# A change to a kernel

A Trainium2 kernel in raw Bass. Each change is traced through the code before it is run; then its result is given, and at the end why.

## The inputs

From the reference program:

~~~python
D_MODEL = 1024
BATCH = 1
SEQ = 1024
DEPTH = 1
CHUNK = 64
QUERY_BLOCK = 128
FOX_HEAD_DIM = 64
N_FOX_HEADS = (D_MODEL // 2) // FOX_HEAD_DIM
D_FOX = N_FOX_HEADS * FOX_HEAD_DIM
GDN_HEAD_DIM = 128
N_GDN_HEADS = (D_MODEL // 2) // GDN_HEAD_DIM
D_GDN = N_GDN_HEADS * GDN_HEAD_DIM
D_MIX = D_FOX + D_GDN
CONV_K = 4
D_FF = 4 * D_MODEL
EPS = 1e-6
PROJ_SIZES = (D_FOX, D_FOX, D_FOX, N_FOX_HEADS, D_GDN, D_GDN, D_GDN, N_GDN_HEADS, N_GDN_HEADS, D_GDN)
D_PROJ = sum(PROJ_SIZES)
kernel_name = "fox_gdn_hymba_sandwich_block"
_drawn_inputs = setup_inputs
def setup_inputs(seed: int = 0) -> dict:
    key = jax.random.key(seed)
    ks = jax.random.split(key, 16)
    f32 = jnp.float32
    def gain(k, n):
        return 1.0 + 0.1 * jax.random.normal(k, (n,), f32)
    x = jax.random.normal(ks[0], (BATCH, SEQ, D_MODEL), f32)
    pre_mix_norm = gain(ks[1], D_MODEL)
    w_in = jax.random.normal(ks[2], (D_MODEL, D_PROJ), f32) * D_MODEL ** -0.5
    fox_f_bias = 3.0 + 0.5 * jax.random.normal(ks[3], (N_FOX_HEADS,), f32)
    fox_out_norm = gain(ks[4], FOX_HEAD_DIM)
    gdn_conv_w = jax.random.normal(ks[5], (CONV_K, 3 * D_GDN), f32) * CONV_K ** -0.5
    gdn_a_log = jnp.log(jax.random.uniform(ks[6], (N_GDN_HEADS,), f32, 1.0, 16.0))
    dt = jnp.exp(jax.random.uniform(ks[7], (N_GDN_HEADS,), f32, np.log(1e-3), np.log(1e-1)))
    gdn_dt_bias = dt + jnp.log(-jnp.expm1(-dt))
    gdn_out_norm = gain(ks[8], GDN_HEAD_DIM)
    w_out = jax.random.normal(ks[9], (D_MIX, D_MODEL), f32) * D_MIX ** -0.5
    post_mix_norm = gain(ks[10], D_MODEL)
    pre_mlp_norm = gain(ks[11], D_MODEL)
    w_up = jax.random.normal(ks[12], (D_MODEL, D_FF), f32) * D_MODEL ** -0.5
    w_down = jax.random.normal(ks[13], (D_FF, D_MODEL), f32) * D_FF ** -0.5
    post_mlp_norm = gain(ks[14], D_MODEL)
    return {"x": x, "pre_mix_norm": pre_mix_norm, "w_in": w_in, "fox_f_bias": fox_f_bias,
            "fox_out_norm": fox_out_norm, "gdn_conv_w": gdn_conv_w, "gdn_a_log": gdn_a_log,
            "gdn_dt_bias": gdn_dt_bias, "gdn_out_norm": gdn_out_norm, "w_out": w_out,
            "post_mix_norm": post_mix_norm, "pre_mlp_norm": pre_mlp_norm, "w_up": w_up,
            "w_down": w_down, "post_mlp_norm": post_mlp_norm}
def setup_inputs(seed=0):
    import zlib
    import numpy as np
    out = dict(_drawn_inputs(seed))
    spreads = {}
    factors = {}
    for name, (base, spread) in spreads.items():
        noise = np.random.default_rng([zlib.crc32(name.encode()), seed]).standard_normal(out[name].shape)
        drawn = base * np.exp(spread * noise) if base else spread * noise
        out[name] = __import__('jax').numpy.asarray(drawn.astype(out[name].dtype))
    for name, factor in factors.items():
        out[name] = (out[name] * factor).astype(out[name].dtype)
    return out
~~~

## The kernel

This version passes the check below. Parts that the changes do not touch are left out, as marked.

~~~python
from contextlib import ExitStack
import itertools
import concourse.bass as bass
from concourse import mybir
F32 = mybir.dt.float32
F32R = mybir.dt.float32r
BF16 = mybir.dt.bfloat16
ALU = mybir.AluOpType
ACT = mybir.ActivationFunctionType
AX_X = mybir.AxisListType.X
P = 128
SEQ = 1024
D = 1024
KT = D // P
NT = SEQ // P
HALF = SEQ // 2
# ... lines 17 to 40 left out
PAIR_KINDS = [("FV", 0), ("GZ", 0), ("GQ", 0), ("FQ", 0), ("GK", 0), ("FK", 0), ("GV", 0),
# ... lines 42 to 50 left out
HT = NT // 2
# ... lines 52 to 66 left out
FOX_CHUNKS = [(i, c) for i, (_, _, qb) in enumerate(FOX_TILES) for c in range(qb // 4 + 1)]
# ... lines 68 to 124 left out
def list_fox():
    for i, (_, _, qb) in enumerate(FOX_TILES):
# ... lines 127 to 214 left out
def sp_times(item, start, wire):
# ... lines 216 to 221 left out
    held, busy = {"fox": (3.2, 4.9), "g": (0.5, 2.2)}.get(item[1], (0.5, 1.12))
    wire = max(start + 2.3, wire) + busy
    return start + held, wire + 0.2, wire
def times_of(engine, item):
    if engine == "sp":
        held, lands, _ = sp_times(item, 0.0, 0.0)
# ... lines 228 to 241 left out
def fill_follows(p, what, g, lev):
    before = [reader((p, w, g, l)) for w, l in {
        "X": [("TX", lev - 1)] * (lev > BASE), "TX": [("X", lev), ("XR", lev - 1)],
        "XR": [] if lev < BASE else [("TX", lev)] if lev < LEVELS - 1 else [("X", lev), ("XR", lev - 1)],
        "W": [("XR", LEVELS - 1), ("k", 0)], "U": [("XR", LEVELS - 1), ("v", 0)]}.get(what, [])]
    if what in ("fv", "z", "k", "q", "v"):
        before.append(("sp", "load", what, p))
    elif what in ("N", "A"):
        before += [("sp", "load", w, p) for w in ("k", "q")[:1 if what == "N" else 2]]
    elif (what, lev) in (("X", BASE), ("XR", BASE - 1)):
# ... lines 252 to 265 left out
        before = FOX_CHUNKS[max(m - 2, 0)]
        return [("act", "exp", n)] + [("pe", "turn") + FOX_CHUNKS[m - 1]] * (m >= 1) + [(copied_by(*before), "copy") + before] * (m >= 2)
    if kind == "pv":
        before = [(copied_by(n, c), "copy", n, c), reader((FOX_TILES[n][0], "fv", 1, 0))]
# ... lines 270 to 272 left out
    before = [reader((n, w, c // HT, 0)) for w in "UA"] + [("pool", "qd", n), ("pool", "kd", (n, "k", 1, 0))]
# ... lines 274 to 276 left out
def act_follows(kind, n=None, c=0):
    if kind == "square":
        p, what, g, _ = n
# ... lines 280 to 284 left out
        before = norms_before("gdn", p - 2, 1) if what == "z" else last_state(p - 2) if what == "W" else []
# ... lines 286 to 301 left out
        before = divmod(NCHUNK * n + c - 1, NCHUNK)
# ... lines 303 to 312 left out
def dve_follows(kind, n, c=0):
    if kind in ("mean", "scale", "kb"):
        p, what, g, _ = n
# ... lines 316 to 324 left out
        before = [fill(*n)]
        if what == "v":
            before += [("pool", "power", (p, "k", g, 0))] + [fill(p - 1, "U", g, 0)] * (p >= 1)
        elif what in ("N", "A"):
# ... lines 329 to 341 left out
        before = FOX_TILES[n - 2][2] // 4
# ... lines 343 to 370 left out
def sp_follows(kind, what, n=0):
# ... lines 372 to 382 left out
    return [fill(n - 1, what, 1, 0)] + [fill(n - 1, w, 1, 0) for w in {"k": "NA", "q": "A"}.get(what, "")] + [("pool", "qd", n - 1)] * (what == "q")
# ... lines 384 to 390 left out
    after, way = {key: [] for key in before}, {}
# ... lines 392 to 424 left out
def plan():
    order = {engine: [item for item, _ in BEGUN[engine]] for engine in ENGINES}
    done = {(engine,) + item: t for engine in ENGINES for item, t in BEGUN[engine]}
    keys = [(engine,) + item for engine in ENGINES for item in ITEMS[engine] if (engine,) + item not in done]
    before = {key: follows(key) for key in keys}
# ... lines 430 to 447 left out
    while open_keys:
        read = {bank: FREE_FROM["act"] * (bank > 3) if key is None else done[bank_reader(key)] for bank, key in holder.items() if key is None or bank_reader(key) in done}
        bank = min(read, key=read.get) if read else None
# ... lines 451 to 490 left out
TAIL = numbered(TAILS)
MEAN = numbered([item[1] for item in ORDER["dve"] if item[0] == "tail_mean"])
NORM_SUM = numbered_of("dve", "mean")
K_SCALE = numbered_of("dve", "scale")
FOX_RR = numbered([tail for tail in MEAN if tail[0] == "fox"])
NORMS = [item[1:] for item in ORDER["dve"] if item[0] == "tail_norm"]
NORM = numbered(NORMS)
# ... lines 498 to 503 stand in the diff
    return (6, 7, 5, 4, 3) if f < IN_PRE else (1, 6, 7, 5, 2, 4, 3)
IN_SPLIT_ORDER, IN_UP_ORDER = list(IN_BEFORE), list(IN_BEFORE)
for _f in range(NPAIR):
    IN_SPLIT_ORDER += [(_f, i) for i in in_turns(_f)]
    IN_UP_ORDER += [(_f, i) for i in ((1, 6, 5, 7, 2, 4, 3) if _f == NPAIR - 1 else in_turns(_f))]
IN_UP, IN_SPLIT = numbered(IN_UP_ORDER), numbered(IN_SPLIT_ORDER)
def in_ring_of(f, i):
    if (f, i) in IN_BEFORE:
        return ("A", "X", "B", "A")[IN_BEFORE.index((f, i))]
    return {1: "A", 2: "B"}.get(i, i)
IN_RING_BEFORE, _user = {}, {}
for _n in IN_SPLIT_ORDER:
    IN_RING_BEFORE[_n] = _user.get(in_ring_of(*_n))
    _user[in_ring_of(*_n)] = _n
def in_splits_after(f, i):
    if f + 1 == NPAIR:
        return ()
    count, target = IN_SPLIT[(0, 3)], 0
    for g in range(f + 1):
        for j in in_turns(g):
            count = max(count, target)
            target = IN_SPLIT[(g + 1, j)] if (g + 1, j) not in IN_BEFORE else 0
            if (g, j) == (f, i):
                return IN_SPLIT_ORDER[count:max(count, target)]
# ... lines 528 to 540 left out
def build(nc, x, pre_mix_norm, w_in, fox_f_bias, fox_out_norm, gdn_conv_w, gdn_a_log,
# ... lines 542 to 548 left out
    with ExitStack() as ctx:
        def sem(name):
            return ctx.enter_context(nc.semaphore(name))
        ps = ctx.enter_context(nc.psum_tensor("ps", [P, 8 * 512], F32))
        def banks(first, count=1):
            return ps[:, first * 512:(first + count) * 512]
        def placed(name, at, shape, dt=F32):
            return nc.alloc_sbuf_tensor_at(name, shape, dt, offset=at)
        HK = KT // 2
# ... lines 558 to 573 left out
        x_ss = placed("x_ss", 146208, [P, NT])
# ... lines 575 to 580 left out
        x_in = [placed(f"x_in{s}", at, [P, D]) for s, at in enumerate((212928, 217024, 221120, 225216, 196544, 200640))]
        x_n = [placed(f"x_n{s}", 127232 + 4096 * s, [P, D]) for s in range(2)]
        x_sq = placed("x_sq", 135424, [P, D])
        pre_row = placed("pre_row", 139520, [P, D])
        gate_w = placed("gate_w", 163776, [P, KT, P])
        gate_w_hi = placed("gate_w_hi", 204736, [P, KT, P], F32R)
        gate_w_lo = placed("gate_w_lo", 208832, [P, KT, P], F32R)
        gate_y = placed("gate_y", 131328, [P, SEQ])
# ... lines 589 to 594 stand in the diff
        i_b22 = placed("i_b22", 94336, [P, HK, HALF])
        i_t1 = placed("i_t1", 102528, [P, HK, HALF])
        i_t3 = placed("i_t3", 110720, [P, HK, HALF])
        I_BT_AT = {6: 147392, 7: 163776, 5: 180160, 4: 196544, 3: 212928}
        i_bt_hi = {i: placed(f"i_bt_hi{i}", at, [P, HK, HALF], F32R) for i, at in I_BT_AT.items()}
        i_bt_lo = {i: placed(f"i_bt_lo{i}", at + 8192, [P, HK, HALF], F32R) for i, at in I_BT_AT.items()}
        i_bt_raw = {6: i_raw[:, 0:HK, :], 7: i_t3[:, :, :], 5: i_t1[:, :, :], 4: i_raw[:, HK:KT, :], 3: i_b22[:, :, :]}
        i_top = [placed(f"i_top{s}", 20608 + 4096 * s, [P, KT, P]) for s in range(2)]
# ... lines 603 to 669 left out
        gate_ps = banks(6, 2)
        turned_ps = banks(4)
        scan_ps, fox_s = banks(0), banks(4, 2)
        def fox_t(n):
            return banks(BANK[("pe", "turn") + FOX_CHUNKS[n]])
        def fox_o(i):
            return banks(BANK[("pe", "pv", i, 0)])
        def late_scan(h, c):
            return banks(BANK[("pe", "scan_o", h, c)])
        def bank(f):
            return banks(BANK[("pe", "fill", FILLS[f])])
# ... lines 681 to 686 left out
        def tokens(n):
            return slice(HALO + n * HALF, HALO + (n + 1) * HALF)
# ... lines 689 to 705 left out
        gate_w_loaded = sem("gate_w_loaded")
        group_loaded = [sem(f"group_loaded{s}") for s in range(18)]
        x_square = sem("x_square")
# ... lines 709 to 711 left out
        x_turned = sem("x_turned")
        x_hi = sem("x_hi")
        x_raw = sem("x_raw")
        x_lo = sem("x_lo")
# ... lines 716 to 720 left out
        gate_w_hi_ready = sem("gate_w_hi_ready")
# ... lines 722 to 760 left out
        v_new_ready = sem("v_new_ready")
        state_ready = sem("state_ready")
        o_read = sem("o_read")
        late_out = sem("late_out")
        k_hi_ready = sem("k_hi_ready")
        k_lo_ready = sem("k_lo_ready")
        q_hi_ready = sem("q_hi_ready")
        q_ready = sem("q_ready")
# ... lines 769 to 774 stand in the diff
        fox_read = sem("fox_read")
        gdn_square_done = sem("gdn_square_done")
        rr_ready = sem("rr_ready")
        norm_sum = sem("norm_sum")
        scale_step = sem("scale_step")
        tail_mean = sem("tail_mean")
        tail_power = sem("tail_power")
        z_normed = sem("z_normed")
# ... lines 783 to 793 left out
        BT_PARTS = (slice(0, 3 * P), slice(3 * P, 4 * P), slice(0, 4 * P))
        POST_ORDER = []
        for _f in range(NPAIR):
            if _f >= 1 and not pair_is_conv(_f - 1) and PAIR_KINDS[_f - 1][0] in ("GZ", "FQ"):
                POST_ORDER.append((_f - 1, 0))
            if _f >= 2 and pair_is_conv(_f - 2):
                POST_ORDER.append((_f - 2, 1))
            if _f >= 1 and not pair_is_conv(_f - 1) and PAIR_KINDS[_f - 1][0] in ("GZ", "FQ"):
                POST_ORDER.append((_f - 1, 1))
            if _f >= 1 and pair_is_conv(_f - 1):
                POST_ORDER.append((_f - 1, 0))
# ... lines 805 to 811 stand in the diff
            return 4 * f + I_S_ORDER.index(i) + 1
        def i_weights(f, i):
            top, bot = i_top[f % 2], i_bot[f % 2]
            if i == 1:
                return top[:, 0:HK, :]
            if i == 2:
                return top[:, HK:KT, :]
            if i == 4:
# ... lines 820 to 946 left out
        def mixed_banks(t):
            return banks(6, 2) if t == 1 else fox_s
        def m_high(t):
            return m_hi[t % 2] if t else m_first
        def out_banks(t):
            return banks(2 * (t % 2), 2)
# ... lines 953 to 961 left out
        UP, SPLIT = numbered(UP_ORDER), numbered(SPLIT_ORDER)
        def ring_of(f, i):
            if (f, i) in BEFORE:
                return ("A", "X", "B")[BEFORE.index((f, i)) % 3]
            return {1: "A", 2: "B"}.get(i, i)
        RING_BEFORE = {}
        ring_user = {}
        for n in SPLIT_ORDER:
            RING_BEFORE[n] = ring_user.get(ring_of(*n))
            ring_user[ring_of(*n)] = n
        def splits_after(f, i):
            if f + 1 == FP:
                return ()
            count, target = SPLIT[(0, 3)], 0
            for g in range(f + 1):
                for j in up_turns(g):
                    count = max(count, target)
                    target = SPLIT[(g + 1, j)] if (g + 1, j) not in BEFORE else 0
                    if (g, j) == (f, i):
                        return SPLIT_ORDER[count:max(count, target)]
# ... lines 982 to 989 left out
        def c_bank(f, which):
            return banks(4 * (f % 2) + "abcd".index(which))
# ... lines 992 to 1021 left out
        def d_bank(p, m):
            return banks(4 * SET_OF[p] + m)
        def wd_wait(eng, quadrant, kf):
            j = [q == quadrant and a <= kf < b for q, a, b in WD_GROUPS].index(True)
            eng.wait_ge(group_loaded[j], 32 if j < 2 * NT else 16)
# ... lines 1027 to 1044 left out
        def _(sp):
            def load_x(t):
                if t >= 6:
                    sp.wait_ge(x_normed, t - 5)
                sp.dma_start(x_in[t % 6][:, :], x[t * P:(t + 1) * P, :]).then_inc(group_loaded[t], 16)
# ... lines 1050 to 1066 left out
            sp.dma_start(gate_w[:, :, ROW_CUM:ROW_CUM + FOX_HEADS], w_in_k[:, :, FF:FF + FOX_HEADS]).then_inc(gate_w_loaded, 16)
            sp.dma_start(gate_w[:, :, ROW_BETA:ROW_BETA + GDN_HEADS], w_in_k[:, :, GB:GB + GDN_HEADS]).then_inc(gate_w_loaded, 16)
            sp.dma_start(gate_w[:, :, ROW_G:ROW_G + GDN_HEADS], w_in_k[:, :, GA:GA + GDN_HEADS]).then_inc(gate_w_loaded, 16)
# ... lines 1070 to 1098 left out
            def load_c(kind, h):
                if h >= 1:
                    for what in {"k": "kNA", "q": "qA"}.get(kind, kind):
# ... lines 1102 to 1143 left out
            def load_w_out(c):
# ... lines 1145 to 1149 left out
                sp.dma_start(w_out_raw[c % 7][:, :, :], w_out_k[:, :, c * P:(c + 1) * P]).then_inc(group_loaded[NT + c], 16)
# ... lines 1151 to 1187 left out
            def load_lanes(p):
                for g in range(2):
                    sp.wait_ge(dve_prep, DVE_PREP[("read", (p, "N", g, 0))])
                for b in range(NBLOCK):
                    rows = slice(BLOCK * b, BLOCK * (b + 1))
# ... lines 1193 to 1196 left out
            def store_lanes(p):
# ... lines 1198 to 1205 left out
                for b in range(NBLOCK):
                    rows = slice(BLOCK * b, BLOCK * (b + 1))
# ... lines 1208 to 1272 left out
            def store_act(f, i):
                tile = {4: c22[f % 2], 2: c21[f % 2], 1: c11[f % 3]}.get(i)
# ... lines 1275 to 1297 left out
            def load_wd(j):
# ... lines 1299 to 1306 left out
                sp.dma_start(wd[quadrant][:, a:b, :], w_down[(FP * r + a) * P:(FP * r + b) * P, c * HALF:(c + 1) * HALF]
                             .rearrange("(k p) n -> p k n", p=P)).then_inc(group_loaded[j], 16)
# ... lines 1309 to 1333 left out
                        sp.wait_ge(xn_stored[s], 16 * HT)
                    sp.dma_start(xn_top[:, :, :], xn_dram[0:HALF, :].rearrange("(t p) d -> p t d", p=P)).then_inc(late_loaded, 16)
                    sp.dma_start(xn_bot[:, :, :], xn_dram[HALF:SEQ, :].rearrange("(t p) d -> p t d", p=P)).then_inc(late_loaded, 16)
            for n in range(NT):
                t = final_tile(n)
                src = c_top[:, t, :] if t < HT else c_bot[:, t - HT, :]
                sp.wait_ge(final_ready, n + 1)
                sp.dma_start(out[t * P:(t + 1) * P, :], src).then_inc(stored, 16)
# ... lines 1342 to 1357 stand in the diff
                if IN_RING_BEFORE[n] is not None:
                    act.wait_ge(i_done, IN_UP[IN_RING_BEFORE[n]])
                elif r == 7:
                    act.wait_ge(x_turned, NT)
                elif r == 5:
                    act.wait_ge(x_bt_lo, I_BT[(6, 1)])
                elif r in (4, 3):
                    act.wait_ge(x_bt_lo, I_BT[(4, 2)])
                nc.scalar.activation(i_ring_hi[r][:, :, :], i_weights(f, i), ACT.Copy).then_inc(i_hi_ready, 1)
            def bt_hi_part(i, part):
# ... lines 1368 to 1373 left out
                elif i == 7:
                    act.wait_ge(x_lo, HT + tiles)
                else:
                    act.wait_ge(x_raw, HT + tiles)
# ... lines 1378 to 1381 left out
                nc.scalar.activation(i_bt_hi[i][:, :, cols], i_bt_raw[i][:, :, cols], ACT.Copy).then_inc(x_bt_hi, 1)
            def p1_out(f):
                after(act, f, 1)
                if f >= 3:
                    act.wait_ge(i_step, in_c(f - 3, "u2"))
                elif f == 2:
                    act.wait_ge(gate_dve, 4)
                    act.wait_ge(gate_act, 5)
                nc.scalar.activation(i_p1[f % 3][:, :], i_bank(f, "a"), ACT.Copy).then_inc(i_p1_copied, 1)
# ... lines 1391 to 1398 left out
            def c11_out(f):
                after(act, f, 2)
                side_free(f)
                nc.scalar.activation(o_top[f % 2][:, tokens(0)], i_bank(f, "a"), ACT.Copy).then_inc(i_c11_copied, 1)
            def tap0(f, s):
# ... lines 1404 to 1415 left out
                nc.scalar.activation(conv_y[s][:, :], side(f, s)[:, 0:SEQ], ACT.Copy, scale=conv_tap(f, s, 0)).then_inc(tap0_done, 1)
            def post(f, s):
                kind, _ = PAIR_KINDS[f]
                if pair_is_conv(f):
                    act.wait_ge(conv_step, conv_count(f, len(CONV_OPS) // 2 * (s + 1)))
                    nc.scalar.activation(conv_y[s][:, :], conv_y[s][:, :], ACT.Silu).then_inc(post_done, 1)
                    return
                act.wait_ge(i_step, in_c(f, "c12"))
                act.wait_ge(i_c11_copied, f + 1)
                tile = side(f, s)[:, HALO:HALO + SEQ]
                if kind == "GZ":
# ... lines 1427 to 1455 stand in the diff
                for i in (6, 7):
                    bt_hi_part(i, part)
            i_hi(0, 6)
            i_hi(0, 7)
            c11_out(0)
            c11_out(1)
            bt_hi_part(4, 2)
            i_hi(0, 5)
# ... lines 1464 to 1469 left out
            i_hi(0, 4)
            i_hi(0, 3)
# ... lines 1472 to 1487 left out
            def k_hi(n):
# ... lines 1489 to 1493 left out
                nc.scalar.activation(k_parts(n)[:, :], kk_raw[:, :], ACT.Copy).then_inc(k_hi_ready, 1)
# ... lines 1495 to 1506 left out
            def square(name):
                p, what, g, _ = name
# ... lines 1509 to 1511 left out
                if what == "k":
                    if p >= 1:
                        act.wait_ge(pool_prep, POOL_PREP[("kd", (p - 1, "k", g, 0))])
                    nc.scalar.activation(kn[:, g, :, :], bank4(FILL[name] - 1), ACT.Square).then_inc(act_prep, 1)
# ... lines 1516 to 1518 left out
                nc.scalar.activation(q_sq[:, :, :], bank4(FILL[name] - 1), ACT.Square).then_inc(act_prep, 1)
            def read(name):
                p, what, g, _ = name
                s, four = p % 2, slice(4 * g, 4 * g + 4)
                if what == "mask":
                    act.wait_ge(filled, FILL[name])
                    for i, tile in enumerate(level_masks()):
                        done = nc.scalar.activation(tile, bank4(FILL[name] - 1)[:, i, :], ACT.Copy)
                    done.then_inc(act_prep, 1)
                    return
                dst = {"fv": v_tok[s][:, four, :], "z": z_tok[s][:, four, :],
                       "XR": r_inv[:, g, :, :], "W": w_all[s][:, four, :]}.get(what)
# ... lines 1531 to 1535 left out
                if what == "X":
                    half = bank(FILL[name] - 1)[HB:, 0:4 * HB].rearrange("p (t d) -> p t d", t=4)
                    nc.scalar.activation(xb[HB:, g, :, 0:HB], half, ACT.Copy).then_inc(act_prep, 1)
# ... lines 1539 to 1541 left out
                nc.scalar.activation(dst, bank4(FILL[name] - 1), ACT.Copy).then_inc(act_prep, 1)
            def p_chunk(i, c):
# ... lines 1544 to 1548 left out
                nc.scalar.activation(probs_t[n % 2][:, 0:nb, :], fox_t(n)[:, 0:nb * P].rearrange("p (t d) -> p t d", t=nb), ACT.Copy).then_inc(pt_copied[n % 2], 1)
            def queries(i):
# ... lines 1551 to 1557 left out
                nc.scalar.activation(q_hi[i % 2][:, :], q2[n % 2][:, qb * P:(qb + 1) * P], ACT.Copy).then_inc(q_hi_ready, 1)
            def fox_exps(i):
# ... lines 1560 to 1564 left out
                nc.scalar.activation(probs[i % 2][:, 0:nk], probs[i % 2][:, 0:nk], ACT.Exp, bias=row_min[:, i % 2:i % 2 + 1], scale=-1.0,
                                     accum_out=row_sum[:, n % 2, qb:qb + 1]).then_inc(fox_exp, 1)
            def fox_out(i):
# ... lines 1568 to 1574 left out
                nc.scalar.activation(mixed_fox(qb // HT, h)[:, qb % HT, hh * FOX_DIM:(hh + 1) * FOX_DIM], fox_o(i)[:, 0:FOX_DIM], ACT.Copy)
                if i >= 1:
                    act.wait_ge(fox_read, i)
                nc.scalar.activation(sq_fox[:, :], fox_o(i)[:, 0:FOX_DIM], ACT.Square, accum_out=fox_ss[:, hh, qb:qb + 1]).then_inc(fox_read, 1)
            def o_out(h, c):
# ... lines 1580 to 1586 left out
                nc.scalar.activation(mixed_gdn(c // HT, h)[:, c % HT, :], src, ACT.Copy).then_inc(o_read, 1)
            def gdn_square(h, c):
# ... lines 1589 to 1594 left out
                nc.scalar.activation(sq_gdn[:, :], mixed_gdn(c // HT, h)[:, c % HT, :], ACT.Square,
                                     accum_out=gdn_ss[:, c:c + 1]).then_inc(gdn_square_done, 1)
            def w_hi_part(c):
                act.wait_ge(group_loaded[NT + c], 16)
# ... lines 1599 to 1601 left out
                nc.scalar.activation(big_hi[:, :, c * P:(c + 1) * P], w_out_raw[c % 7][:, :, :], ACT.Copy).then_inc(w_out_hi, 1)
            def m_hi_part(t):
# ... lines 1604 to 1608 left out
                nc.scalar.activation(m_high(t)[:, :, :], mixed_banks(t).rearrange("p (k m) -> p k m", k=KT), ACT.Copy).then_inc(m_hi_ready, 1)
            heads = iter(ORDER["act"])
            def take(count):
                for item in itertools.islice(heads, count):
# ... lines 1613 to 1639 left out
            for f in range(NPAIR):
                for n, i in enumerate(in_turns(f)):
                    if i == 1:
                        p1_out(f)
                    elif i == 2:
                        c11_out(f)
                    for g, j in in_splits_after(f, i):
                        i_hi(g, j)
# ... lines 1648 to 1655 left out
                    if f == NPAIR - 1:
                        take({1: 1, 3: 4, 6: 1}.get(n, 0))
# ... lines 1658 to 1670 left out
            def out_square(t):
# ... lines 1672 to 1674 left out
                nc.scalar.activation(y_buf[t % 2][:, :], out_banks(t), ACT.Square, accum_out=o_ss[:, t:t + 1]).then_inc(o_square, 1)
            def x_new_square(t):
                act.wait_ge(x_new_ready, t + 1)
                nc.scalar.activation(y_buf[t % 2][:, :], x_t[t % 2][:, :], ACT.Square, accum_out=o_ss[:, NT + t:NT + t + 1]).then_inc(o_square, 1)
            def h2_out(t):
                act.wait_ge(h2_turned, t + 1)
                if t < HT:
                    cols = slice(t * P, (t + 1) * P)
                    turned = banks(6, 2).rearrange("p (k m) -> p k m", k=KT)
                    nc.scalar.activation(ba_hi[:, :, cols], turned, ACT.Copy).then_inc(h2_hi_ready, 1)
                    nc.scalar.activation(h_raw[:, :, cols], turned, ACT.Copy).then_inc(h2_raw_ready, 1)
                else:
                    cols = slice((t - HT) * P, (t - HT + 1) * P)
                    nc.scalar.activation(h_b22[:, :, cols], banks(7).rearrange("p (k m) -> p k m", k=HK), ACT.Copy).then_inc(h2_raw_ready, 1)
            def up_hi(f, i):
# ... lines 1690 to 1707 left out
                nc.scalar.activation(ring_hi[r][:, :, :], up_weights(f, i), ACT.Copy).then_inc(u_hi_ready, 1)
            def bt_hi_part(i, part):
                begin, tiles = BT_PIECES[(i, part)]
                cols = slice(begin * P, tiles * P)
# ... lines 1712 to 1725 left out
                nc.scalar.activation(bt_hi[i][:, :, cols], bt_raw[i][:, :, cols], ACT.Copy).then_inc(bt_hi_ready, 1)
            def first_bank(f):
                return banks((0, 4, 5)[f]) if f < NPRE else c_bank(f, "a")
            def p1_out(f):
                act.wait_ge(up_done, UP[(f, 1)])
                if f >= 3:
                    act.wait_ge(c_step, c_count(f - 3, "u2"))
                elif f == 2:
                    act.wait_ge(xn_stored[0], 16 * HT)
                    act.wait_ge(h2_normed, NT - 1)
                nc.scalar.activation(p1_buf[f % 3][:, :], first_bank(f), ACT.Copy).then_inc(p1_copied, 1)
            def c11_out(f):
# ... lines 1738 to 1747 left out
                nc.scalar.activation(c11[f % 3][:, :], c11[f % 3][:, :], ACT.Square).then_inc(c11_ready, 1)
# ... lines 1749 to 1760 left out
            p1_out(0)
            up_hi(2, 1)
            x_new_square(NT - 1)
            p1_out(1)
# ... lines 1765 to 1768 left out
            p1_out(2)
# ... lines 1770 to 1782 left out
            for f in range(FP):
                for i in up_turns(f):
                    if i == 1:
                        p1_out(f)
# ... lines 1787 to 1790 left out
            def d_hi(n):
# ... lines 1792 to 1805 left out
                nc.scalar.activation(da_hi[s][:, :], a_raw[n % 4][:, :], ACT.Copy).then_inc(d_hi_ready, 1)
                wait_moving(act, n)
                nc.scalar.activation(db_hi[s][:, :], d_moving(n), ACT.Copy).then_inc(d_hi_ready, 1)
            def p1_twice(m):
# ... lines 1810 to 1815 left out
                nc.scalar.activation(banks(4 + m), banks(m), ACT.Copy).then_inc(evac_act, 1)
            def c11_block(m):
                act.wait_ge(d_done, 2 * FP)
                nc.scalar.activation(c_top[:, m, 0:HALF], banks(m), ACT.Copy).then_inc(evac_act, 1)
            def u_block(m):
# ... lines 1821 to 1823 left out
                nc.scalar.activation(c_bot[:, m, HALF:D], banks(4 + m), ACT.Copy).then_inc(evac_act, 1)
            def v_block(m):
                act.wait_ge(d_done, 4 * FP)
                nc.scalar.activation(c_bot[:, m, 0:HALF], banks(m), ACT.Copy).then_inc(evac_act, 1)
            def u_back(m):
                act.wait_ge(evac_act, E_V + m + 1)
                nc.scalar.activation(banks(m), c_bot[:, m, HALF:D], ACT.Copy).then_inc(evac_act, 1)
            def bottom_square(m):
# ... lines 1832 to 1834 left out
                nc.scalar.activation(sq_buf[:, :], c_bot[:, m, :], ACT.Square, accum_out=o_ss[:, 2 * NT + m:2 * NT + m + 1]).then_inc(o_square, 1)
            def top_left_square(m):
# ... lines 1837 to 1839 left out
                nc.scalar.activation(sq_buf[:, 0:HALF], c_top[:, m, 0:HALF], ACT.Square, accum_out=top_ss[:, m:m + 1]).then_inc(top_sum, 1)
            def top_right_square(m):
# ... lines 1842 to 1846 left out
                nc.scalar.activation(sq_buf[:, 0:HALF], banks(4 + m), ACT.Square, accum_out=o_ss[:, n:n + 1]).then_inc(o_square, 1)
# ... lines 1848 to 1864 left out
                elif p == 6 and 9 <= k < 9 + HT:
                    top_left_square(k - 9)
            for m in range(HT):
                top_right_square(m)
        @block.vector
        def _(dve):
            def x_out(t):
                turned = x_banks(t).rearrange("p (k m) -> p k m", k=KT)
# ... lines 1873 to 1883 stand in the diff
            def i_lo(f, i):
                r = in_ring_of(f, i)
                dve.wait_ge(i_hi_ready, IN_SPLIT[(f, i)])
                nc.vector.tensor_tensor(i_ring_lo[r][:, :, :], i_weights(f, i), i_ring_hi[r][:, :, :].bitcast(F32), ALU.subtract).then_inc(i_lo_ready, 1)
            def bt_lo_part(i, part):
                cols = BT_PARTS[part]
                dve.wait_ge(x_bt_hi, I_BT[(i, part)])
# ... lines 1891 to 1901 stand in the diff
                    dve.wait_ge(x_turned, t - 1)
# ... lines 1903 to 1914 stand in the diff
            nc.vector.tensor_tensor(gate_w_lo[:, :, :], gate_w[:, :, :], gate_w_hi[:, :, :].bitcast(F32), ALU.subtract).then_inc(gate_w_lo_ready, 1)
            bt_lo_part(5, 0)
            bt_lo_part(3, 0)
            x_out(NT - 1)
            bt_lo_part(5, 1)
            bt_lo_part(3, 1)
            for part in range(2):
                for i in (6, 7):
                    bt_lo_part(i, part)
            i_lo(0, 6)
            i_lo(0, 7)
# ... lines 1926 to 1930 left out
            i_lo(0, 5)
            bt_lo_part(4, 2)
            log_rows = slice(ROW_CUM, ROW_BETA + GDN_HEADS)
            g_rows = slice(ROW_G, ROW_G + GDN_HEADS)
            r_rows = slice(ROW_REST, ROW_REST + GDN_HEADS)
# ... lines 1936 to 1957 left out
            def gates_out(half):
                dve.wait_ge(gate_turned, 2 + half)
                cols = slice(half * HT, (half + 1) * HT)
# ... lines 1961 to 1996 left out
            def k_lo(n):
                dve.wait_ge(k_hi_ready, n + 1)
                lower = slice(FOX_DIM, 2 * FOX_DIM)
                nc.vector.tensor_tensor(k_parts(n)[lower, :], kk_raw[lower, :], k_parts(n)[lower, :].bitcast(F32), ALU.subtract).then_inc(k_lo_ready, 1)
            def norm_mean(name):
                p, what, g, _ = name
# ... lines 2003 to 2013 left out
            def norm_scale(name):
                p, _, g, _ = name
                four = slice(4 * g, 4 * g + 4)
# ... lines 2017 to 2024 left out
            def k_grown(name):
                p, _, g, _ = name
# ... lines 2027 to 2079 left out
            def read(name):
                p, what, g, lev = name
                s, four = p % 2, slice(4 * g, 4 * g + 4)
# ... lines 2083 to 2117 left out
            def fox_scores(i):
# ... lines 2119 to 2124 left out
                nc.vector.tensor_tensor_reduce(out=probs[i % 2][:, 0:nk], in0=fox_s[:, 0:nk], in1=cum_row[n % 2][:, 0:nk], scale=-1.0,
                                               scalar=-LOWEST, op0=ALU.add, op1=ALU.min,
                                               accum_out=row_min[:, i % 2:i % 2 + 1]).then_inc(fox_max, 1)
# ... lines 2128 to 2140 left out
            def mean(tail):
                what, n, half = tail
                cols = slice(half * HT, (half + 1) * HT)
# ... lines 2144 to 2173 left out
            def take(count):
                for item in itertools.islice(heads, count):
# ... lines 2176 to 2205 left out
            i_lo(0, 4)
            c_out(0, 7)
            i_lo(0, 3)
            for f in range(NPAIR):
                for n, i in enumerate(in_turns(f)):
                    if i > 2 and (f, i) not in ((0, 6), (0, 7)):
                        c_out(f, i)
                    for g, j in in_splits_after(f, i):
                        i_lo(g, j)
# ... lines 2215 to 2223 left out
                    if f == NPAIR - 1:
                        take({2: 1, 4: 1, 5: 1}.get(n, 0))
# ... lines 2226 to 2231 left out
            def h2_lo_part(t):
                dve.wait_ge(h2_raw_ready, t + 1)
                cols = slice(t * P, (t + 1) * P)
                nc.vector.tensor_tensor(ba_lo[:, :, cols], banks(6, 2).rearrange("p (k m) -> p k m", k=KT), ba_hi[:, :, cols].bitcast(F32),
                                        ALU.subtract).then_inc(h2_lo_ready, 1)
            def t1_part(t):
                cols = slice((t - HT) * P, (t - HT + 1) * P)
                dve.wait_ge(h2_turned, t + 1)
                nc.vector.tensor_tensor(h_t1[:, :, cols], banks(6).rearrange("p (k m) -> p k m", k=HK), h_raw[:, 0:HK, cols],
                                        ALU.subtract).then_inc(t1_ready, 1)
            def t3_part(t):
                cols = slice((t - HT) * P, (t - HT + 1) * P)
                dve.wait_ge(h2_raw_ready, t + 1)
                nc.vector.tensor_tensor(h_t3[:, :, cols], h_b22[:, :, cols], banks(6).rearrange("p (k m) -> p k m", k=HK),
# ... lines 2246 to 2268 left out
            def bt_lo_part(i, part):
                begin, end = BT_PIECES[(i, part)]
                cols = slice(begin * P, end * P)
# ... lines 2272 to 2286 left out
            def t2_part(t):
                cols = slice((t - HT) * P, (t - HT + 1) * P)
# ... lines 2289 to 2292 left out
            def t4_part(t):
                cols = slice((t - HT) * P, (t - HT + 1) * P)
# ... lines 2295 to 2372 left out
            def c22_block(m):
                dve.wait_ge(d_done, 5 * FP)
                dve.wait_ge(evac_act, E_BACK + m + 1)
                nc.vector.tensor_tensor(c_bot[:, m, HALF:D], banks(4 + m), c_bot[:, m, 0:HALF], ALU.add).then_inc(evac_dve, 1)
            def c21_block(m):
                dve.wait_ge(d_done, 6 * FP)
                nc.vector.tensor_tensor(c_bot[:, m, 0:HALF], banks(m), c_bot[:, m, 0:HALF], ALU.add).then_inc(evac_dve, 1)
# ... lines 2380 to 2401 left out
            def top_finish(m):
# ... lines 2403 to 2405 left out
                nc.vector.scalar_tensor_tensor(out=right, in0=banks(4 + m), scalar=o_rs[:, n:n + 1], in1=post_mlp_row[:, HALF:D],
# ... lines 2407 to 2432 left out
        def _(pool):
            nc.gpsimd.memset(minus_half[:, :], -0.5).then_inc(cleared, 1)
            nc.gpsimd.memset(zeros[:, :], 0.0).then_inc(cleared, 1)
            nc.gpsimd.memset(gate_w[:, :, :], 0.0).then_inc(cleared, 1)
# ... lines 2437 to 2443 left out
            def x_t24_part(t):
                cols = slice((t - HT) * P, (t - HT + 1) * P)
                pool.wait_ge(x_t1, t - HT + 1)
                pool.wait_ge(x_raw, t + 1)
                nc.gpsimd.tensor_tensor(i_raw[:, 0:HK, cols], i_b22[:, :, cols], i_t1[:, :, cols], ALU.subtract).then_inc(x_t24, 1)
                pool.wait_ge(x_t24, 2 * (t - HT) + 1)
                nc.gpsimd.tensor_tensor(i_raw[:, HK:KT, cols], i_raw[:, HK:KT, cols], i_raw[:, 0:HK, cols], ALU.subtract).then_inc(x_t24, 1)
# ... lines 2451 to 2473 left out
            pool.wait_ge(x_square, NT)
# ... lines 2475 to 2498 left out
            def k_decayed(name):
                p, _, g, _ = name
                four = slice(4 * g, 4 * g + 4)
# ... lines 2502 to 2523 left out
            def power(tail):
                what, n, half = tail
                cols = slice(half * HT, (half + 1) * HT)
# ... lines 2527 to 2570 left out
            def t24_part(t):
                cols = slice((t - HT) * P, (t - HT + 1) * P)
# ... lines 2573 to 2648 left out
                    t_part(i, kf)
            for kf in range(FP):
                t_part(4, kf)
            for kf in range(FP):
                t_part(5, kf)
            for n in range(NT):
                power(2 * NT + n)
        @block.tensor
# ... lines 2657 to 2664 stand in the diff
            def in_up(f, i):
                r = in_ring_of(f, i)
                acc = i_bank(f, {1: "a", 2: "a", 6: "b", 7: "c", 4: "c", 5: "d", 3: "d"}[i])
                if i == 1:
                    b_hi, b_lo = i_ba_hi[:, 0:HK, :], i_ba_lo[:, 0:HK, :]
                elif i == 2:
                    b_hi, b_lo = i_ba_hi[:, HK:KT, :], i_ba_lo[:, HK:KT, :]
                else:
                    b_hi, b_lo = i_bt_hi[i][:, :, :], i_bt_lo[i][:, :, :]
                pe.wait_ge(i_lo_ready, IN_SPLIT[(f, i)])
                if i == 2:
                    pe.wait_ge(i_p1_copied, f + 1)
                elif i == 4:
                    if f == 0:
                        pe.wait_ge(x_bt_lo, I_BT[(4, 2)])
                    pe.wait_ge(i_step, in_c(f, "u3"))
                elif i == 3:
# ... lines 2682 to 2687 stand in the diff
                    pe.wait_ge(gate_read, 2)
                elif f >= 2 and i == 1:
                    pe.wait_ge(i_c11_copied, f - 1)
                    if f == 3:
                        pe.wait_ge(gates_copied, 4)
                        pe.wait_ge(gates_exp, 4)
                elif f >= 2:
                    pe.wait_ge(i_step, in_c(f - 2, {6: "u2", 7: "c21", 5: "c12"}[i]))
                first = i in (1, 6, 7, 5)
                for k in range(HK):
                    nc.tensor.matmul(acc, i_ring_hi[r][:, k, :], b_hi[:, k, :], start=(first and k == 0), stop=False, skip_group_check=True)
                    nc.tensor.matmul(acc, i_ring_hi[r][:, k, :], b_lo[:, k, :], start=False, stop=False, skip_group_check=True)
                    last = nc.tensor.matmul(acc, i_ring_lo[r][:, k, :], b_hi[:, k, :], start=False, stop=(k == HK - 1), skip_group_check=True)
                last.then_inc(i_done, 1)
            def gate_products(half, terms):
                acc = gate_ps[:, half * HALF:(half + 1) * HALF]
                for n, (first_k, b_hi, b_lo) in enumerate(terms):
                    if half == 1 and n >= 1:
                        pe.wait_ge(x_bt_lo, I_BT[(5 if n == 1 else 3, 1)])
                    for k in range(HK):
                        w_hi, w_lo = gate_w_hi[:, first_k + k, :], gate_w_lo[:, first_k + k, :]
# ... lines 2709 to 2712 left out
            def turn_gates(half):
                if half == 0:
                    pe.wait_ge(gate_dve, 5)
                    pe.wait_ge(gate_act, 5)
                    pe.wait_ge(conv_ready, 1)
                else:
                    pe.wait_ge(gates_copied, 2)
                    pe.wait_ge(gates_exp, 2)
                for t in range(HT):
# ... lines 2722 to 2737 stand in the diff
            gate_products(0, left)
            gate_products(1, [left[0], (0, i_bt_hi[5][:, :, :], i_bt_lo[5][:, :, :]), (HK, i_bt_hi[3][:, :, :], i_bt_lo[3][:, :, :])])
            def four_products(f, lhs, rhs):
                for i in range(4):
                    last = nc.tensor.matmul(bank(f)[:, i * P:(i + 1) * P], lhs(i), rhs(i), start=True, stop=True)
                last.then_inc(filled, 1)
            def four_halves(f, rows, lhs, rhs):
                for i in range(4):
# ... lines 2746 to 2767 left out
            def keep_clock(acc, count):
                for _ in range(count):
                    nc.tensor.matmul(acc[:, 0:P], ident_bf[:, :], causal_bf[:, :], start=True, stop=True)
            def prep(name):
# ... lines 2772 to 2779 left out
                tok = [slice((4 * g + i) * P, (4 * g + i + 1) * P) for i in range(4)]
# ... lines 2781 to 2803 left out
                elif what == "X":
# ... lines 2805 to 2812 left out
                    else:
                        four_halves(f, slice(HB, P), lambda i: n_low[0:HB, g, i, HB:], lambda i: t_inv[0:HB, g, i, 0:HB])
# ... lines 2815 to 2824 left out
                elif what == "XR":
                    after_act("X", g, lev)
                    after_act("XR", g, lev - 1)
                    four_halves(f, slice(0, HB), lambda i: xb[HB:, g, i, 0:HB], lambda i: r_inv[HB:, g, i, HB:])
# ... lines 2829 to 2918 left out
            def take(count):
                for item in itertools.islice(heads, count):
# ... lines 2921 to 2933 left out
                    elif kind == "keep":
                        pe.wait_ge(masks_ready, 2)
                        bank_is_free(("pe",) + item)
                        keep_clock(banks(BANK[("pe",) + item]), item[2])
                    else:
                        scan_second(n, item[2])
            for f, i in IN_UP_ORDER[len(IN_BEFORE):]:
# ... lines 2941 to 2948 left out
                in_up(f, i)
                if f == NPAIR - 1:
                    take({7: 3, 2: 1, 4: 1}.get(i, 0))
            take(None)
            def turn_h2(t):
# ... lines 2954 to 2956 left out
                for k in range(KT):
                    last = nc.tensor.transpose(banks(6, 2)[:, k * P:(k + 1) * P], y_buf[t % 2][:, k * P:(k + 1) * P], ident)
# ... lines 2959 to 2962 left out
            keep_clock(banks(3), 24)
            for t in range(NT):
# ... lines 2965 to 2969 left out
                for n in range(2):
# ... lines 2971 to 2974 left out
                    acc = banks(2 * (t % 2) + n)
                    cols = slice(n * HALF, (n + 1) * HALF)
# ... lines 2977 to 2983 left out
            def up(f, i):
# ... lines 2985 to 2987 left out
                acc = banks((0, 4, 5)[f]) if (f, i) in BEFORE else c_bank(f, acc)
# ... lines 2989 to 3032 left out
            def d_product(n, m, start, stop):
                s, acc = d_slot(n), d_bank(n // FP, m)
                cols = slice(m * P, (m + 1) * P)
# ... lines 3036 to 3108 left out
~~~

## The check

Each version is built for the chip and then run in the instruction-level simulator with its race detector on. The run must end, and the outputs must be finite and agree with the reference within bounds. A version can fail by a data race, a semaphore race, a deadlock, NaN or inf, wrong values, a read of memory that it has not written, or a refusal by the build. The simulator fills memory that was never written with NaN and refuses most reads of bytes that still belong to an earlier tile. The race detector takes semaphore waits and drains, with what follows from them, as order. Queue order serves between TensorE's matmuls and transposes, except in the row-tile case below; on another engine it does not order a compute instruction's write after an earlier compute instruction's read, whatever the distance. It also counts as data races, when nothing orders them, two engines on one PSUM bank and 32-partition quadrant, reads included; two matmuls from different row tiles of one tiling mode into one bank and quadrant; and two Pool instructions in which different Q7 cores both read or both write the same 16 partitions, the cores being counted from each operand's start partition. A wait on an engine's compute instruction covers its earlier compute instructions. Most reads of SBUF or PSUM bytes last written under another tensor's name are refused, padding included.

## Change 1, to the kernel above

~~~diff
--- before.py
+++ after.py
@@ -498,6 +498,7 @@
 LATE_OUT = numbered([key[2:] for key in BANK if key[1] == "scan_o"])
 def norms_of(t):
     return max(count for (_, (_, tile)), count in NORM.items() if tile == t)
+WARM = (80, 16, 16, 12)
 IN_PRE = 2
 IN_BEFORE = [(0, 1), (1, 1), (0, 2), (1, 2)]
 def in_turns(f):
@@ -589,6 +590,7 @@
         gate_u = placed("gate_u", 110848, [P, SEQ])
         gate_rows = gate_u
         keep = placed("keep", 114944, [P, SEQ])
+        warm = placed("warm", 147392, [P, P], BF16)
         i_ba_hi = placed("i_ba_hi", 45184, [P, KT, HALF], F32R)
         i_ba_lo = placed("i_ba_lo", 61568, [P, KT, HALF], F32R)
         i_raw = placed("i_raw", 77952, [P, KT, HALF])
@@ -769,6 +771,7 @@
         fox_scored = sem("fox_scored")
         fox_max = sem("fox_max")
         fox_exp = sem("fox_exp")
+        warm_ready = sem("warm_ready")
         fox_turned = sem("fox_turned")
         pt_copied = [sem(f"pt_copied{s}") for s in range(2)]
         fox_pv = sem("fox_pv")
@@ -805,7 +808,9 @@
         POST_ORDER.append((NPAIR - 2, 1))
         POST = numbered(POST_ORDER)
         def x_banks(t):
-            return banks(6 if t % 2 == 0 else 2, 2)
+            return banks({2: 0, 3: 4}.get(t, 6 if t % 2 == 0 else 2), 2)
+        def x_banks_before(t):
+            return t - 4 if t < 6 else t - 2
         def i_bank(f, which):
             return banks(4 * (f % 2) + "abcd".index(which))
         def i_s_count(f, i):
@@ -1342,16 +1347,22 @@
             sp.wait_ge(stored, 32 + 16 * NT)
         @block.scalar
         def _(act):
-            def x_out(t):
+            def x_square_of(t):
+                act.wait_ge(group_loaded[t], 16)
+                if t >= 1:
+                    act.wait_ge(x_square, t)
+                nc.scalar.activation(x_sq[:, :], x_in[t % 6][:, :], ACT.Square, accum_out=x_ss[:, t:t + 1]).then_inc(x_square, 1)
+            def x_high(t):
+                act.wait_ge(x_turned, t + 1)
+                nc.scalar.activation(i_ba_hi[:, :, t * P:(t + 1) * P], x_banks(t).rearrange("p (k m) -> p k m", k=KT), ACT.Copy).then_inc(x_hi, 1)
+            def x_copy(t):
                 act.wait_ge(x_turned, t + 1)
                 turned = x_banks(t).rearrange("p (k m) -> p k m", k=KT)
                 if t < HT:
-                    cols = slice(t * P, (t + 1) * P)
-                    nc.scalar.activation(i_ba_hi[:, :, cols], turned, ACT.Copy).then_inc(x_hi, 1)
-                    nc.scalar.activation(i_raw[:, :, cols], turned, ACT.Copy).then_inc(x_raw, 1)
+                    act.wait_ge(x_lo, t + 1)
+                    nc.scalar.activation(i_raw[:, :, t * P:(t + 1) * P], turned, ACT.Copy).then_inc(x_raw, 1)
                 else:
-                    cols = slice((t - HT) * P, (t - HT + 1) * P)
-                    nc.scalar.activation(i_b22[:, :, cols], turned[:, HK:KT, :], ACT.Copy).then_inc(x_raw, 1)
+                    nc.scalar.activation(i_b22[:, :, (t - HT) * P:(t - HT + 1) * P], turned[:, HK:KT, :], ACT.Copy).then_inc(x_raw, 1)
             def i_hi(f, i):
                 n, r = (f, i), in_ring_of(f, i)
                 wait_i_weights(act, f, i)
@@ -1427,29 +1438,35 @@
                     nc.scalar.activation(tile, tile, ACT.Silu).then_inc(post_done, 1)
                 else:
                     nc.scalar.activation(tile, tile, ACT.Copy, scale=FOX_DIM ** -0.5).then_inc(post_done, 1)
-            for t in range(NT):
-                act.wait_ge(group_loaded[t], 16)
-                if t >= 1:
-                    act.wait_ge(x_square, t)
-                nc.scalar.activation(x_sq[:, :], x_in[t % 6][:, :], ACT.Square, accum_out=x_ss[:, t:t + 1]).then_inc(x_square, 1)
-                if t == 3:
-                    i_hi(0, 1)
-                if t == 4:
-                    i_hi(1, 1)
-                if t == 5:
-                    act.wait_ge(gate_w_loaded, 48)
-                    nc.scalar.activation(gate_w_hi[:, :, :], gate_w[:, :, :], ACT.Copy).then_inc(gate_w_hi_ready, 1)
-                if t >= 2:
-                    x_out(t - 2)
-                if t == 6:
-                    i_hi(0, 2)
-                    p1_out(0)
-            x_out(NT - 2)
+            x_square_of(0)
+            x_square_of(1)
+            x_square_of(2)
+            x_high(0)
+            x_square_of(3)
+            x_high(1)
+            i_hi(0, 1)
+            x_copy(0)
+            x_high(2)
+            x_square_of(4)
+            x_high(3)
+            for t in range(1, HT):
+                x_copy(t)
+            i_hi(1, 1)
+            x_square_of(5)
+            p1_out(0)
+            i_hi(0, 2)
+            x_copy(4)
+            x_square_of(6)
+            act.wait_ge(gate_w_loaded, 48)
+            nc.scalar.activation(gate_w_hi[:, :, :], gate_w[:, :, :], ACT.Copy).then_inc(gate_w_hi_ready, 1)
+            x_square_of(7)
+            x_copy(5)
             i_hi(1, 2)
             p1_out(1)
+            x_copy(6)
             bt_hi_part(5, 0)
             bt_hi_part(3, 0)
-            x_out(NT - 1)
+            x_copy(NT - 1)
             bt_hi_part(5, 1)
             bt_hi_part(3, 1)
             for part in range(2):
@@ -1873,11 +1890,11 @@
                 if t < HT:
                     cols = slice(t * P, (t + 1) * P)
                     dve.wait_ge(x_hi, t + 1)
-                    dve.wait_ge(x_raw, t + 1)
                     nc.vector.tensor_tensor(i_ba_lo[:, :, cols], turned, i_ba_hi[:, :, cols].bitcast(F32), ALU.subtract).then_inc(x_lo, 1)
                 else:
                     cols = slice((t - HT) * P, (t - HT + 1) * P)
                     dve.wait_ge(x_turned, t + 1)
+                    dve.wait_ge(x_raw, t - HT + 1)
                     nc.vector.tensor_tensor(i_t1[:, :, cols], turned[:, 0:HK, :], i_raw[:, 0:HK, cols], ALU.subtract).then_inc(x_t1, 1)
                     dve.wait_ge(x_raw, t + 1)
                     nc.vector.tensor_tensor(i_t3[:, :, cols], i_b22[:, :, cols], turned[:, 0:HK, :], ALU.subtract).then_inc(x_lo, 1)
@@ -1891,11 +1908,10 @@
                 if i == 4:
                     dve.wait_ge(gate_done, 2)
                 nc.vector.tensor_tensor(i_bt_lo[i][:, :, cols], i_bt_raw[i][:, :, cols], i_bt_hi[i][:, :, cols].bitcast(F32), ALU.subtract).then_inc(x_bt_lo, 1)
-            for t in range(NT):
+            def x_mean_of(t):
                 dve.wait_ge(x_square, t + 1)
                 nc.vector.tensor_scalar(x_ms[:, t:t + 1], x_ss[:, t:t + 1], 1.0 / D, EPS, ALU.mult, ALU.add).then_inc(x_mean, 1)
-                if t >= 2:
-                    x_out(t - 2)
+            def x_norm(t):
                 if t == 0:
                     dve.wait_ge(pre_row_loaded, 16)
                 if t >= 2:
@@ -1903,12 +1919,32 @@
                 dve.wait_ge(x_power, t + 1)
                 nc.vector.scalar_tensor_tensor(out=x_n[t % 2][:, :], in0=x_in[t % 6][:, :], scalar=x_rs[:, t:t + 1], in1=pre_row[:, :],
                                                op0=ALU.mult, op1=ALU.mult).then_inc(x_normed, 1)
-                if t == 4:
-                    i_lo(0, 1)
-                if t == 5:
-                    i_lo(1, 1)
-                if t == 6:
-                    i_lo(0, 2)
+            nc.vector.memset(warm[:, :], 0.0).then_inc(warm_ready, 1)
+            x_mean_of(0)
+            x_norm(0)
+            x_mean_of(1)
+            x_norm(1)
+            x_mean_of(2)
+            x_norm(2)
+            x_mean_of(3)
+            x_out(0)
+            x_norm(3)
+            x_out(1)
+            i_lo(0, 1)
+            x_out(2)
+            x_mean_of(4)
+            x_out(3)
+            x_norm(4)
+            i_lo(1, 1)
+            x_mean_of(5)
+            x_norm(5)
+            x_out(4)
+            i_lo(0, 2)
+            x_mean_of(6)
+            x_norm(6)
+            x_mean_of(7)
+            x_out(5)
+            x_norm(7)
             x_out(NT - 2)
             i_lo(1, 2)
             dve.wait_ge(gate_w_hi_ready, 1)
@@ -2657,8 +2693,9 @@
         def _(pe):
             def turn_x(t):
                 pe.wait_ge(x_normed, t + 1)
-                if t >= 2:
-                    pe.wait_ge(x_lo, t - 1)
+                if t >= HT:
+                    pe.wait_ge(x_lo, x_banks_before(t) + 1)
+                    pe.wait_ge(x_raw, x_banks_before(t) + 1)
                 for k in range(KT):
                     last = nc.tensor.transpose(x_banks(t)[:, k * P:(k + 1) * P], x_n[t % 2][:, k * P:(k + 1) * P], ident)
                 last.then_inc(x_turned, 1)
@@ -2682,6 +2719,9 @@
                     pe.wait_ge(i_step, in_c(f, "c22"))
                 elif (f, i) == (0, 1):
                     pe.wait_ge(x_lo, HT)
+                    pe.wait_ge(x_raw, HT - 1)
+                elif (f, i) == (1, 1):
+                    pe.wait_ge(x_raw, HT)
                 elif f == 0 and i in (6, 7):
                     pe.wait_ge(x_bt_lo, I_BT[(i, 1)])
                 elif f == 1 and i in (7, 5):
@@ -2722,16 +2762,24 @@
                     cols = slice((half * HT + t) * P, (half * HT + t + 1) * P)
                     last = nc.tensor.transpose(turned_ps[:, t * P:(t + 1) * P], gate_rows[:, cols], ident)
                 last.then_inc(gate_turned, 1)
+            def warm_up(count):
+                for _ in range(count):
+                    nc.tensor.matmul(x_banks(3)[:, 0:P], warm[:, :], warm[:, :], start=True, stop=True)
+            pe.wait_ge(warm_ready, 1)
+            warm_up(WARM[0])
             pe.wait_ge(ident_loaded, 16)
-            for t in range(5):
+            for t in range(HT):
                 turn_x(t)
+                if t < HT - 1:
+                    warm_up(WARM[t + 1])
             in_up(0, 1)
+            turn_x(4)
+            in_up(1, 1)
             turn_x(5)
-            in_up(1, 1)
+            in_up(0, 2)
             turn_x(6)
-            in_up(0, 2)
+            in_up(1, 2)
             turn_x(7)
-            in_up(1, 2)
             pe.wait_ge(gate_w_lo_ready, 1)
             pe.wait_ge(x_lo, NT - 1)
             left = [(0, i_ba_hi[:, 0:HK, :], i_ba_lo[:, 0:HK, :]), (HK, i_ba_hi[:, HK:KT, :], i_ba_lo[:, HK:KT, :])]
~~~

### Trace

1. Hunks in order.
 - `WARM = (80, 16, 16, 12)` is a constant.
 - `warm` is [P, P] bf16 at 147392, 256 bytes per partition.
 - `warm_ready` is a new semaphore.
 - `x_banks` now maps t=0..7 to first banks 6, 2, 0, 4, 6, 2, 6, 2. `x_banks_before` gives 4→0, 5→1, 6→4, 7→5.
 - ScalarE: `x_out` becomes `x_square_of`, `x_high` and `x_copy` (`x_hi`, `x_raw`), and the loop is unrolled in a new order.
 - VectorE: the `x_raw` wait moves in `x_out`, `x_mean_of` and `x_norm` are split, `warm` is memset, and the order is new.
 - TensorE: new waits in `turn_x`, `in_up(0,1)` and `in_up(1,1)`; `warm_up`; new order.

2. Bank reuse between transposes. Tile 4 takes banks 6,7 from tile 0, 5 takes 2,3 from 1, 6 takes 6,7 from 4, and 7 takes 2,3 from 5. `turn_x` waits `x_lo` and `x_raw` at `x_banks_before(t) + 1`, so 1, 2, 5, 6. ScalarE increments `x_raw` in the order 0,1,...,7 and VectorE increments `x_lo` in the same order. For t<4 the readers are `x_high`, VectorE's subtract and `x_copy`. The subtract waits `x_hi`, so `x_lo`+`x_raw` cover all three. For t≥4 `x_lo` comes after `x_t1` on VectorE and `x_raw` covers ScalarE. Tiles 0 to 3 have eight distinct banks and need no wait.

3. Do ScalarE and VectorE meet in one bank? The old VectorE wait on `x_raw` is gone for t<HT. Now `x_high(t)` → `x_hi` → subtract → `x_lo` → `x_copy(t)`, which has `act.wait_ge(x_lo, t + 1)`. The three reads are a chain. For t≥HT ScalarE reads `turned[:, HK:KT, :]` (bank 7 or 3) and VectorE `turned[:, 0:HK, :]` (bank 6 or 2). No collision.

4. Does a product overwrite unread tile data? `i_bank(0,"a")` is bank 0, holding tile 2: `in_up(0,1)` waits `x_lo` 4 and `x_raw` 3, which is `x_copy(2)`. `i_bank(1,"a")` is bank 4, holding tile 3: `in_up(1,1)` waits `x_raw` 4, with `x_lo` 4 already met. Banks 1 and 5 hold the other halves of tiles 2 and 3 and are covered by the same waits. The new `elif` takes only (1,1), which matched neither visible later branch, so no printed wait is lost. Each first product has `start` true, so bits left by transposes do not enter the sum.

5. Operands of `in_up(0,1)`: `i_ba_hi` and `i_ba_lo` need four column tiles. `x_lo` 4 implies `x_hi` 4. The split comes through `i_lo_ready` 1. `i_raw` is not read there.

6. `i_raw` for t=4: VectorE reads tile t-4's columns, and the added `dve.wait_ge(x_raw, t - HT + 1)` orders it after `x_copy(t-4)`. Pool overwrites those columns after `x_t1` and `x_raw` t+1, so the previous write and the reads are done.

7. Warm tile. `memset(warm)` increments `warm_ready`, and TensorE waits 1 before the first of 80 matmuls, so no unwritten read. The operands are bf16 in SBUF and the output is 128 fp32 columns of bank 4, which is legal. Bank 4 is read only after `turn_x(3)` overwrites it; both writers are on TensorE with full-height tiles. All `warm_up` calls precede `turn_x(3)`.
 Could another tensor share 147392? `i_bt_hi[6]` does. Its writes on ScalarE come after `x_copy(7)`, thus after `x_turned` 8. TensorE completes matmuls in program order, by the Trainium skill's TensorE page, so the warm reads are finished. `warm` is not read afterward. The ring placements are left out. Ring X is first written in `i_hi(1,1)`, behind `x_high(3)` and `x_turned` 4, also past the warm reads. Rings A and B live on alongside `i_bt_hi[6]` (`in_up(0,6)` follows while pair 1 is split), so they can hardly lie there.

8. Deadlock, by hand.
 - ScalarE squares 0,1,2. VectorE norms 0 and 1; norm 2 needs `x_turned` 1. TensorE turns 0,1,2. `x_high(0)` then square 3.
 - VectorE mean 3, `x_out(0)` (`x_hi` 1), norm 3 (`x_turned` 2), `x_out(1)` (`x_hi` 2 from `x_high(1)`, before `i_hi(0,1)`), `i_lo(0,1)`.
 - ScalarE `x_copy(0)` (`x_lo` 1), `x_high(2)` (`x_turned` 3), square 4, `x_high(3)` (`x_turned` 4; `turn_x(3)` needs only norm 3).
 - VectorE `x_out(2)`, mean 4, `x_out(3)`, norm 4. ScalarE copies 1 to 3 proceed, then `i_hi(1,1)`, square 5.
 - TensorE `in_up(0,1)`, `turn_x(4)` (normed 5), `in_up(1,1)` (split 2 ready). ScalarE `p1_out(0)` needs only the first product, then `i_hi(0,2)`, `x_copy(4)`.
 - VectorE norm 5, `x_out(4)` (turned 5, raw 5), `i_lo(0,2)`. `turn_x(5)` has normed 6. `in_up(0,2)` has split 3 and `i_p1_copied` 1.

9. Continuing: ScalarE square 6, `gate_w_hi` (`gate_w_loaded` 48), square 7, `x_copy(5)` (turned 6). VectorE mean 6, norm 6, mean 7, `x_out(5)` (raw 6), norm 7. `turn_x(6)` has normed 7, lo 5, raw 5. ScalarE `i_hi(1,2)` reuses ring A after product 1, `p1_out(1)` needs product 2, `x_copy(6)` needs turned 7. VectorE `x_out(6)` (raw 7), `i_lo(1,2)`. TensorE `in_up(1,2)` has split 4 and `i_p1_copied` 2, then `turn_x(7)` with normed 8, lo 6, raw 6, then `x_copy(7)`. No cycle.

10. Pool's order of power steps against `x_t24_part` is left out. Formerly VectorE ran mean 6, `x_out(4)`, norm 6, mean 7, `x_out(5)`, norm 7. Now `x_out(4)` comes earlier but still after norm 5, and `x_out(5)` still sits between mean 7 and norm 7. Any Pool order that finished before finishes against this one.

11. Buffers. `x_n[t % 2]`: norm t waits `x_turned` t-1, the turn of t-2. `x_sq`: each square waits the earlier one. `x_in[0]` and `x_in[1]` reload after `x_normed` 1 and 2, each behind its square through mean and power.
 `i_bt_hi[3]` at 212928 lies over `x_in[0]` and `x_in[1]`. Does `bt_hi_part(3,0)` follow norm 7's read of `x_in[1]`? `x_raw` 7 implies only norm 6, both before and after the change; the remaining waits of `bt_hi_part` are left out, and the diff weakens none visible. ScalarE's preceding items are equivalent: `x_copy(6)`, `i_hi(1,2)`, `p1_out(1)`.

12. `in_up(0,1)` now runs before `turn_x(4)`, so `i_done` 1 no longer implies `x_turned` 5. Printed uses: `p1_out(0)` reads bank 0 only, and `i_hi(1,2)` overwrites ring A only. Neither leans on tile 4. `i_p1`'s address is left out. `gate_products` on banks 6,7 waits `x_lo` 7; that increment follows VectorE's own wait on `x_raw` 7, so `x_copy(6)` in bank 7 is done too.

13. Weighing. No fault was found on the printed lines. The riskiest new access is `in_up(0,1)` writing bank 0 and `in_up(1,1)` writing bank 4 after tiles 2 and 3; `pe.wait_ge(x_raw, HT - 1)` and `pe.wait_ge(x_raw, HT)` close it. The remaining doubt is unseen placements and waits that leaned on the old order. The forecast is a pass.

Verdict before the run: it passes the check (chance of passing: 86 in 100).

### Result

The version passed the check. It also gave the right result on a Trainium2 chip.

## Why change 1 passed

A near version read memory that it had not written, or went out of bounds:

~~~text
RuntimeError: Attempt to read data for sbuf tensor warm_87 (id: 44) accessed memory that's potentially conflicting with
  - warm_f32_86 (line 557, 
~~~

From that version to this one:

~~~diff
--- before.py
+++ after.py
@@ -591,6 +591,5 @@
         gate_rows = gate_u
         keep = placed("keep", 114944, [P, SEQ])
-        warm_f32 = placed("warm_f32", 212928, [P, P // 2])
-        warm = placed("warm", 212928, [P, P], BF16)
+        warm = placed("warm", 147392, [P, P], BF16)
         i_ba_hi = placed("i_ba_hi", 45184, [P, KT, HALF], F32R)
         i_ba_lo = placed("i_ba_lo", 61568, [P, KT, HALF], F32R)
@@ -1361,4 +1360,5 @@
                 turned = x_banks(t).rearrange("p (k m) -> p k m", k=KT)
                 if t < HT:
+                    act.wait_ge(x_lo, t + 1)
                     nc.scalar.activation(i_raw[:, :, t * P:(t + 1) * P], turned, ACT.Copy).then_inc(x_raw, 1)
                 else:
@@ -1445,12 +1445,11 @@
             x_square_of(3)
             x_high(1)
+            i_hi(0, 1)
             x_copy(0)
-            i_hi(0, 1)
             x_high(2)
-            x_copy(1)
+            x_square_of(4)
             x_high(3)
-            x_copy(2)
-            x_square_of(4)
-            x_copy(3)
+            for t in range(1, HT):
+                x_copy(t)
             i_hi(1, 1)
             x_square_of(5)
@@ -1921,5 +1920,5 @@
                 nc.vector.scalar_tensor_tensor(out=x_n[t % 2][:, :], in0=x_in[t % 6][:, :], scalar=x_rs[:, t:t + 1], in1=pre_row[:, :],
                                                op0=ALU.mult, op1=ALU.mult).then_inc(x_normed, 1)
-            nc.vector.memset(warm_f32[:, :], 0.0).then_inc(warm_ready, 1)
+            nc.vector.memset(warm[:, :], 0.0).then_inc(warm_ready, 1)
             x_mean_of(0)
             x_norm(0)
@@ -1934,6 +1933,6 @@
             i_lo(0, 1)
             x_out(2)
+            x_mean_of(4)
             x_out(3)
-            x_mean_of(4)
             x_norm(4)
             i_lo(1, 1)
~~~

The easiest place to break was the new operand `warm`, read by 80 TensorE matmuls before any tile is turned. The checker refuses most reads of bytes last written under another tensor's name. Here `nc.vector.memset(warm[:, :], 0.0).then_inc(warm_ready, 1)` writes all of `warm` under that name, and `pe.wait_ge(warm_ready, 1)` orders the read after it.

The near version placed `warm_f32` and `warm` both at 212928, cleared `warm_f32` and multiplied `warm`. The message names that pair before it is cut off: `warm_87` read, `warm_f32_86` conflicting. The deciding rule comes from the check's text and the message. The two views cover the same 256 bytes per partition. But 212928 is also the address of `x_in[0]`, which the load of tile 0 fills, and no printed wait orders that load against the clearing. The warm matmuls after `turn_x(0)` would also read tile 0's bytes there. So the old address was unsafe apart from the names (not run); the move to 147392 removes this too.

The near version also lacked `act.wait_ge(x_lo, t + 1)` in `x_copy`. This version has it, so ScalarE's second read of a bank follows VectorE's subtract. The PSUM page counts ScalarE and VectorE reads of one bank and quadrant at once as a collision. The near version's message does not reach that point, so that fault there is not run.

The trace in hindsight. The forecast was right. Step 7 decided it through the `warm` memset and `warm_ready`, though it never stated the rule about names; step 3 closed the bank collision with the `x_lo` wait.

Step 4 miscounts: "matched neither visible later branch". Four branches are printed after the new one: `f == 0 and i in (6, 7)`, `f == 1 and i in (7, 5)`, `f >= 2 and i == 1`, `f >= 2`. None matches (1,1), so its conclusion stands.

Step 7's "can hardly lie there" about rings A and B is a guess on left-out placements; step 10 infers over Pool's unseen order; step 11 leans on left-out waits of `bt_hi_part`; step 12 lacks the `i_p1` address. The pass settles these for the checker, and the correct chip run agrees.

To carry over. When a change adds a scratch operand placed by address, check that the write before its first read uses the same tensor name and is waited for. When it splits PSUM readers over ScalarE and VectorE, check that a wait chains the reads of each bank.
